# A change to a kernel

A Trainium2 kernel in raw Bass. Each change is traced through the code before it is run; then its result is given, and at the end why.

## The inputs

From the reference program:

~~~python
D_MODEL = 1024
BATCH = 1
SEQ = 256
DEPTH = 1
GLA_HEADS = 4
GLA_DK = 128
GLA_DV = 256
GLA_RANK = 16
GLA_TAU = 16.0
GLA_CHUNK = 64
MOBA_HEADS = 8
MOBA_DH = 64
MOBA_BLOCK = 256
MOBA_TOPK = 3
MOBA_Q_CHUNK = 16
REL_BUCKETS = 32
REL_MAX_DIST = 128
D_FF = 2816
CONV_W = 3
EPS = 1e-6
N_BRANCHES = 2
NEG_INF = -1e30
GLA_QK_W = GLA_HEADS * GLA_DK
GLA_V_W = GLA_HEADS * GLA_DV
MOBA_W = MOBA_HEADS * MOBA_DH
IN_SPLITS = (GLA_QK_W, GLA_QK_W, GLA_V_W, GLA_V_W, GLA_RANK, MOBA_W, MOBA_W, MOBA_W, N_BRANCHES * D_MODEL)
D_IN = 2 * GLA_QK_W + 2 * GLA_V_W + GLA_RANK + 3 * MOBA_W + N_BRANCHES * D_MODEL
D_MIX = D_MODEL
SB_HEADS = 8
SB_HEAD_DIM = 64
SB_WIDTH = SB_HEADS * SB_HEAD_DIM
POOL_WINDOWS = (2, 4, 8, 16)
POOL_GROUPS = len(POOL_WINDOWS)
POOL_WIDTH = D_MIX - SB_WIDTH
POOL_GROUP_DIM = POOL_WIDTH // POOL_GROUPS
IN_PROJ_COLS = 3 * SB_WIDTH + POOL_WIDTH
Q_BLOCK = 128
N_MEM = 256
MEM_HEADS = 4
MEM_HEAD_DIM = D_MODEL // MEM_HEADS
N_EXPERTS = 32
TOP_K = 4
def setup_inputs(seed=0):
    out = dict(first_inputs(seed))
    for name, value in second_inputs(seed + 1).items():
        if name != "x":
            out[name + "_2"] = value
    for name, value in third_inputs(seed + 2).items():
        if name != "x":
            out[name + "_3"] = value
    return out
def setup_inputs(seed=0):
    import zlib
    import numpy as np
    out = dict(_drawn_inputs(seed))
    spreads = {}
    factors = {'g_mem_q_2': 3.033,
     'b_expert_in_2': 5.637,
     'b_expert_out_2': 5.234,
     'l0_ffn1_norm_3': 3.948,
     'l0_a_q_norm_3': 8.0,
     'l0_a_k_norm_3': 8.0,
     'l0_idx_k_norm_3': 4.017,
     'l0_b_q_norm_3': 6.838,
     'l0_b_k_norm_3': 7.09,
     'l0_b_lq1_3': 3.402,
     'l0_b_lk1_3': 4.471,
     'l0_b_subln_3': 5.632,
     'l0_mem_norm_3': 8.0,
     'l0_mem_src_norm_3': 8.0,
     'l0_mem_q_norm_3': 8.0,
     'l0_mem_k_norm_3': 8.0,
     'l0_ffn2_norm_3': 7.668,
     'l1_ffn1_norm_3': 8.0,
     'l1_mix_norm_3': 8.0,
     'l1_c_q_norm_3': 8.0,
     'l1_c_k_norm_3': 8.0,
     'l1_c_rel_bias_3': 2.872,
     'l1_mem_norm_3': 8.0,
     'l1_mem_src_norm_3': 8.0,
     'l1_mem_q_norm_3': 8.0,
     'l1_mem_k_norm_3': 8.0,
     'l1_ffn2_norm_3': 28.255}
    for name, (base, spread) in spreads.items():
        noise = np.random.default_rng([zlib.crc32(name.encode()), seed]).standard_normal(out[name].shape)
        drawn = base * np.exp(spread * noise) if base else spread * noise
        out[name] = jnp.asarray(drawn.astype(out[name].dtype))
    for name, factor in factors.items():
        out[name] = (out[name] * factor).astype(out[name].dtype)
    return out
~~~

## The kernel

This version passes the check below. Parts that the changes do not touch are left out, as marked.

~~~python
import math
from contextlib import ExitStack
import numpy as np
import concourse.bass as bass
from concourse import mybir
F32 = mybir.dt.float32
ALU = mybir.AluOpType
ACT = mybir.ActivationFunctionType
AX_X = mybir.AxisListType.X
P = 128
T = 256
D = 1024
KT = D // P
CH = 4096
SLOTS = 5
NEG = -1e30
FF = 2816
FT = FF // P
# ... lines 19 to 106 left out
def stream_of(a):
# ... lines 108 to 110 left out
    qa, ka, va, ra, alr, qb, kb, vb, gates = np.split(w, np.cumsum([512, 512, 1024, 1024, 16, 512, 512, 512]), 1)
# ... lines 112 to 165 left out
class Banks:
# ... lines 167 to 169 left out
    def begin(self, pe, key, bank):
        n = self.fills[bank]
        if n:
            pe.wait_ge(self.emptied[bank], n)
        self.fills[bank] += 1
        self.of[key] = (bank, n)
        return bank
    def skip(self, bank, times):
        self.fills[bank] += times
    def wait_filled(self, eng, key):
        bank, n = self.of[key]
        eng.wait_ge(self.filled[bank], n + 1)
        return bank
    def wait_emptied(self, eng, key):
        bank, n = self.of[key]
        eng.wait_ge(self.emptied[bank], n + 1)
def build(nc, stream, small_d, const_d, onehot_d, x_d, mem2_d, mem3_d, b_down_d, tables_d, out_d):
    n_chunks = stream.shape[0]
    with ExitStack() as ctx:
        def sb(name, cols, parts=P):
            return ctx.enter_context(nc.sbuf_tensor(f"sb_{name}", [parts, cols], F32))
        W = [sb(f"weights{s}", CH) for s in range(SLOTS)]
        X, H, SQ = sb("x", KT * T), sb("h", KT * T), sb("squares", KT * T)
# ... lines 193 to 197 left out
        ST, SM, REV = sb("stats", 64), sb("softmax_stats", 32), sb("reversal", P)
        NUMS = ctx.enter_context(nc.sbuf_tensor("sb_numbers", [P, 1 + MORE_LOTS], mybir.dt.int32))
        small, const = sb("small", N_SMALL), sb("const", N_CONST)
        PS = [ctx.enter_context(nc.psum_tensor(f"ps{b}", [P, 512], F32)) for b in range(8)]
        sems = {}
        def sem(name):
            if name not in sems:
                sems[name] = ctx.enter_context(nc.semaphore(name))
            return sems[name]
        banks = Banks([sem(f"bank{b}_filled") for b in range(8)], [sem(f"bank{b}_emptied") for b in range(8)])
        loaded = [sem(f"slot{s}_loaded") for s in range(SLOTS + 1)]
# ... lines 209 to 219 left out
        ident, ones, block64 = C("ident"), C("ones"), C("block64")
# ... lines 221 to 228 left out
        MOE_CHUNKS = 6
# ... lines 230 to 237 left out
        def norm_part(eng, name, part):
            eng.wait_ge(sem("norm_results"), norm_number[name] + part + 1)
        def norm_done(eng, name):
            norm_part(eng, name, norm_parts(name) - 1)
# ... lines 242 to 246 left out
        def squares_free(eng, name):
            if name in LATE:
                eng.wait_ge(sem("squares_summed"), LATE[name] + 1)
            elif NORMS[name]["dst"] is None:
                banks.wait_filled(eng, (name, 0))
# ... lines 252 to 267 left out
        for l in ("l0", "l1"):
            if l == "l1":
                late(full("l1_n1", X, gain_of("l1_ffn1_norm"), H))
            late(full(f"{l}_nmix", X, gain_of(f"{l}_mix_norm"), H))
# ... lines 272 to 275 left out
            late(full(f"{l}_nmem", X, gain_of(f"{l}_mem_norm"), H))
            norm(dict(name=f"{l}_nmq", src=Q, n=4, inv=1.0, eps=eps6_m, dst=None))
            both = 16 + ("l0", "l1").index(l)
            norm(dict(name=f"{l}_nmk", src=R, n=4, group=1, mat=ones, inv=1 / 128, eps=eps6,
                      gain=lambda i, both=both: BOTH_GAINS[:, both:both + 1], dst=R))
            late(full(f"{l}_n2", X, gain_of(f"{l}_ffn2_norm"), H))
        norm(dict(name="l0_nik", src=R[:, 4 * T:], n=1, group=1, mat=block64, inv=1 / 64, eps=eps6,
                  gain=lambda i: S("idx_k"), dst=R[:, 4 * T:]))
        norm(dict(name="l0_nsub", src=O[:, 4 * T:], n=4, group=1, mat=ones, inv=1 / 128, eps=eps6,
# ... lines 285 to 313 left out
        def keys(causal, t):
            return slice(t * T, t * T + (P if causal and t == 0 else T))
# ... lines 316 to 324 left out
        def x_added(eng, name):
            for i in range(4):
                x_part_added(eng, name, i)
        def x_part_added(eng, name, i):
            if name in DOWNS:
                banks.wait_emptied(eng, (name, 4 if i < 2 else 3))
            else:
                banks.wait_emptied(eng, (name, i))
# ... lines 333 to 342 left out
        TOP8, ZERO, IDX_W = ST[:, 32:40], ST[:, 56:58], ST[:, 40:56]
# ... lines 344 to 359 left out
        class Lots:
            def __init__(self, tag, filled, emptied, base, loaded, loaded_base, freed):
                self.tag, self.filled, self.emptied, self.base = tag, filled, emptied, base
                self.loaded, self.loaded_base, self.freed = loaded, loaded_base, freed
            def sem(self, name):
                return sem(f"{self.tag}_{name}")
            def fill(self, i, bank, k):
                return i * PAIR_FILLS[bank] + (self.base[bank] + k)
            def wait_filled(self, eng, i, fill):
                eng.wait_ge(self.filled[fill[0]], self.fill(i, *fill) + 1)
            def wait_emptied(self, eng, i, fill):
                eng.wait_ge(self.emptied[fill[0]], self.fill(i, *fill) + 1)
        first_lots = Lots("expert", banks.filled, banks.emptied, [0] * 4, loaded, [0] * (SLOTS + 1), released)
# ... lines 373 to 381 left out
        TOKEN_SUMS, KEPT = [V[:, i * 512:(i + 1) * 512] for i in range(4)], [V[:, (8 + i) * T:(9 + i) * T] for i in range(4)]
        PROJECTED = [("q", 1), ("k", 0), ("k", 1), ("v", 0), ("v", 1)]
# ... lines 384 to 390 stand in the diff
        seven_at, seven_number, combined_number = {}, {}, {}
        DOWN_TILES = [range(4 * c, 4 * c + 4) for c in range(4)] + [range(16, 18), range(18, 22)]
        DOWNS = ["w_down", "l0_ffn1_down", "l0_ffn2_down", "l1_ffn1_down", "l1_ffn2_down"]
# ... lines 394 to 398 left out
        def _(pe):
# ... lines 400 to 405 left out
            def mm(out, lhsT, rhs, start, stop, skip=False):
                ins = pe.matmul(out, lhsT, rhs, start=start, stop=stop, skip_group_check=skip)
                if pending[0]:
                    pending[0] = 0
                    ins.then_inc(released, 1)
                    return None
                return ins
            def next_chunk():
# ... lines 414 to 416 left out
                if c < MOE_FIRST:
                    slot, nth = c % SLOTS, c // SLOTS
# ... lines 419 to 425 stand in the diff
                pending[0] = 1
            def ring_bank(key):
                b = ring[0] % 4
                ring[0] += 1
                return banks.begin(pe, key, b)
            def fm(name, src, chunks, pairs=False, norm=None, between={}):
                for c in range(chunks):
                    w = next_chunk()
                    for u in range(2):
                        b = ring_bank((name, 2 * c + u))
                        for m in range(2):
                            col = m * 256 + u * P if pairs else (2 * u + m) * P
# ... lines 438 to 443 stand in the diff
                        if u:
                            end_chunk()
                        if 2 * c + u in between:
                            between[2 * c + u]()
            def fm_unit(name, src, u, norm=None):
# ... lines 449 to 451 left out
                for m in range(2):
                    col = (2 * (u % 2) + m) * P
                    for k in range(KT):
                        if norm and m == 0 and k % 2 == 0:
                            norm_part(pe, norm, k // 2)
# ... lines 457 to 498 left out
            def tm(name, src, chunks, cols=512, at=0, between={}):
                for c in range(chunks):
                    w = next_chunk()
                    for t in range(2):
                        b = ring_bank((name, 2 * c + t))
                        for k in range(KT):
                            ins = mm(PS[b][:, 0:cols], src[k][:, t * P:(t + 1) * P],
                                     w[:, k * 512 + at:k * 512 + at + cols], k == 0, k == KT - 1)
# ... lines 507 to 511 left out
            def down(name, src, before={}, between={}, ready=lambda k: None):
                n = len(src)
                for i in range(4):
                    banks.begin(pe, (name, i), 4 + i)
                for c in range(-(-n // 4)):
                    w = next_chunk()
                    if c in before:
                        before[c]()
# ... lines 520 to 524 left out
                    for k, m in order:
                        if m == 0:
                            ready(k)
# ... lines 528 to 540 left out
            def late_sums(name):
                b = ring_bank((name, 0))
                pe.wait_ge(sem("squares_summed"), LATE[name] + 1)
                if name == "n_mix":
                    pe.wait_ge(sem("const_loaded"), 16)
                if name != "n_moe":
                    mm(PS[b][:, 0:T], ones, tile(SQ, 0), True, False, True)
                for t in range(2):
                    ins = mm(PS[b][:, T + t:T + t + 1], SQ[:, t * P:(t + 1) * P], ones[:, 0:1],
# ... lines 550 to 568 left out
            def sums(name):
                n = NORMS[name]
                begin_norm(name)
                groups = n["n"] // n["group"]
                for u in range(-(-groups // 2)):
                    b = ring_bank((name, u))
                    for g in range(2 * u, min(2 * u + 2, groups)):
                        for k in range(n["group"]):
                            i = g * n["group"] + k
                            if i % 2 == 0:
                                pe.wait_ge(sem("norm_squares"), squares_number[name] + i // 2 + 1)
                            ins = mm(PS[b][:, (g % 2) * T:(g % 2 + 1) * T], n["mat"],
                                     tile(SQ, g * n["group"] + k), k == 0, k == n["group"] - 1)
                    ins.then_inc(banks.filled[b], 1)
            def softmax(name):
                a = ATT[name]
                n = a["heads"]
                for i in range(n + 3):
                    if i < n:
# ... lines 588 to 590 left out
                        for t in range(2 if biased else 0):
                            cols = keys(causal, t)
# ... lines 593 to 595 left out
                        for t in range(2):
                            qs, ks = a["q"](i, t), a["k"](i)
                            cols = keys(causal, t)
# ... lines 599 to 610 left out
            def softmax_pairs(name, fill=lambda p: None):
                a = ATT[name]
                n = a["heads"] // 2
                for p in range(n + 3):
                    if p < n:
                        bs = [ring_bank((name, "logits", 2 * p + e)) for e in range(2)]
                        for e in range(2):
                            for t in range(2):
                                cols = keys(True, t)
# ... lines 620 to 623 left out
                        for t in range(2):
                            cols = keys(True, t)
# ... lines 626 to 752 left out
            def down_seven(name, ready):
                for c, tiles_ in enumerate(DOWN_TILES):
# ... lines 755 to 758 left out
                    pe.wait_ge(sem(ready), tiles_[-1] + 1)
# ... lines 760 to 970 left out
            fm("qa", h, 1, norm="n_mix", between={0: lambda: late_sums("n_mix")})
# ... lines 972 to 984 left out
            fm("ra", h, 2, between={1: lambda: sums("n_gla")})
# ... lines 986 to 995 left out
            down("w_out", tiles(GATES, 8), ready=lambda k: pe.wait_ge(sem("mixed"), k // 2 + 1))
            begin_norm("n_ffn")
            fm("conv", h, FT // 2, pairs=True, norm="n_ffn",
# ... lines 999 to 1009 left out
            for i in range(8 + 2):
                if i < 8:
                    b = banks.begin(pe, ("sb_z", i), 4 + i % 2)
# ... lines 1013 to 1016 left out
                    if i == 0:
                        norm_done(pe, "n_memkv2")
                    memory_unit("mem2", tiles(SOURCE2, 8), i)
                if 1 <= i <= 8:
                    hh = i - 1
                    b = banks.begin(pe, ("sb_after", hh), 6)
# ... lines 1023 to 1025 left out
                    mm(PS[b][:, P:T], ones, ls[:, T:STICK], False, True, True)
                    mm(PS[b][:, T:STICK], C("later"), ls[:, T:STICK], True, True).then_inc(banks.filled[b], 1)
                if i == 5:
                    pe.wait_ge(sem("pooled"), 1)
                    for u in range(2):
                        b = ring_bank(("w_pool", u))
                        for g in (2 * u, 2 * u + 1):
                            ins = mm(PS[b][:, (g % 2) * T:(g % 2 + 1) * T], S("w_pool", g * P, (g + 1) * P),
                                     tile(POOLED, g), True, True)
                        ins.then_inc(banks.filled[b], 1)
                if i >= 2:
# ... lines 1037 to 1045 stand in the diff
            b = ring_bank("router_bias")
            for half_ in range(2):
                ins = mm(PS[b][:, half_ * 16:half_ * 16 + 16], ones[0:1, :], S("b_router", half_ * 16, half_ * 16 + 16)[0:1, :],
                         True, True)
            ins.then_inc(banks.filled[b], 1)
            norm_done(pe, "n_moe")
            b = ring_bank("router")
            for t in range(2):
                for k in range(KT):
                    ins = mm(PS[b][:, t * E:(t + 1) * E], h[k][:, t * P:(t + 1) * P], S("w_router", k * E, (k + 1) * E),
                             k == 0, k == KT - 1)
# ... lines 1057 to 1071 stand in the diff
            for col, first in ((E, C("upto")), (2 * E, ones)):
# ... lines 1073 to 1078 stand in the diff
                ins = pe.transpose(PS[b][0:E, t * P:(t + 1) * P], GATE_TOK[:, t * E:(t + 1) * E], ident)
            ins.then_inc(banks.filled[b], 1)
            banks.wait_emptied(pe, "gates_turned")
# ... lines 1082 to 1094 left out
            def pair(i, L):
                used = [0]
                def begin(fill):
                    pe.wait_ge(L.emptied[fill[0]], L.fill(i, *fill))
                    return PS[fill[0]]
                def weights():
                    n = used[0]
                    used[0] += 1
                    slot = moe_order[n % MOE_CHUNKS]
                    pe.wait_ge(L.loaded[slot], (i * 2 + (n // MOE_CHUNKS + L.loaded_base[slot] + 1)) * 16)
                    return moe_slots[slot]
                def turn(c):
                    L.wait_emptied(pe, i, MULTIPLIED[c])
                    ps = begin(TURNED[c])
# ... lines 1109 to 1112 left out
                for g, fill in enumerate(GATHERED):
                    ps = begin(fill)
# ... lines 1115 to 1120 left out
                begin(MULTIPLIED[0])
                begin(MULTIPLIED[1])
                for fill in GATHERED:
                    L.wait_emptied(pe, i, fill)
                own = [slice(e * LOT, (e + 1) * LOT) for e in range(2)]
# ... lines 1126 to 1129 left out
                for c in range(4):
                    w = [weights(), weights()]
                    ps = begin(MULTIPLIED[c])
# ... lines 1133 to 1145 left out
                ps = [begin(fill) for fill in RESULT]
# ... lines 1147 to 1169 left out
                ps = begin(GATES_TURNED)
# ... lines 1171 to 1183 left out
            with pe.If(pe.value_load(NUMS[0:1, 0:1]) > LOT):
                for t in range(2):
                    ins = pe.matmul(PS[0][0:E, 0:2], CHOSEN[:, t * E:(t + 1) * E], ones[:, 0:2], start=t == 0, stop=t == 1)
# ... lines 1187 to 1191 left out
                pe.matmul(PS[0][:, 0:MORE_LOTS], ones[0:E, :], MORE_E, start=True, stop=True)
                pe.matmul(PS[0][:, MORE_LOTS:2 * MORE_LOTS], ones[0:E, :], MORE_W, start=True, stop=True
# ... lines 1194 to 1293 left out
        def _(act):
# ... lines 1295 to 1319 left out
            def squares_only(name, ready):
                n = NORMS[name]
                if last_norm[0]:
                    squares_free(act, last_norm[0])
                last_norm[0] = name
                for part in range(norm_parts(name)):
                    ready(act, part)
                    cols = slice(2 * part * T, min(2 * part + 2, n["n"]) * T)
                    if "first" in n:
                        for i in (2 * part, 2 * part + 1):
                            act.activation(tile(SQ, i), tile(n["src"], i), ACT.Square, scale=n["first"]["gain"](i))
                        act.activation(R[:, cols], n["src"][:, cols], ACT.Square).then_inc(sem("norm_squares"), 1)
                    else:
                        act.activation(SQ[:, cols], n["src"][:, cols], ACT.Square).then_inc(sem("norm_squares"), 1)
# ... lines 1334 to 1336 left out
            def roots(name, units=None):
                n = NORMS[name]
                groups = n["n"] // n["group"]
                if name in BY_LOG:
                    logs_and_exps()
                for u in range(-(-groups // 2)) if units is None else units:
                    g = min(2, groups - 2 * u)
                    b = banks.wait_filled(act, (name, u))
                    sums_ = tile(SQ, 2 * u, g)
                    if name not in BY_LOG:
                        act.activation(sums_, PS[b][:, 0:g * T], ACT.Sqrt, bias=n["eps"],
                                       scale=n["inv"]).then_inc(banks.emptied[b], 1)
                        continue
                    link(act.activation(sums_, PS[b][:, 0:g * T], ACT.Ln, bias=n["eps"], scale=n["inv"]))
                    act.activation(sums_, sums_, ACT.Exp, scale=-0.5).then_inc(banks.emptied[b], 1)
            def late_root(name):
                n = NORMS[name]
                b = banks.wait_filled(act, (name, 0))
                cols = slice(T if name == "n_moe" else 0, T if name == "n_memkv2" else T + 2)
# ... lines 1356 to 1364 left out
            def exps(slot, b, causal, factor=None):
                for t in range(2):
                    cols = keys(causal, t)
# ... lines 1368 to 1414 left out
            def x_ready(name):
                return lambda eng, part: x_part_added(eng, name, part)
            def swiglu(l, nth, before):
                name = f"{l}_ffn{nth}"
                squares_only(f"{l}_n{nth}", before)
                late_root(f"{l}_n{nth}")
# ... lines 1421 to 1432 left out
                for c in range(1, BY_SEVEN):
                    g = seven_number[name, c]
                    if c == 2 and "first" in NORMS[f"{l}_n{nth}"]:
                        first_root(f"{l}_n{nth}")
# ... lines 1437 to 1459 left out
            def memory(l, qn, before):
                name = "mem2" if l == "b2" else f"{l}_mem"
                squares_only(qn, before)
                late_root(qn)
                if l != "b2":
                    squares_only(f"{l}_nmq", x_ready(f"{name}_q"))
# ... lines 1466 to 1496 left out
            def memory_gains(l):
                act.wait_ge(sem(f"{l}_mem_loaded"), 16)
                for i in range(KT):
                    act.activation(tile(H, i), tile(H, i), ACT.Identity, scale=S(f"{l}_mem_src_norm", i, i + 1)
# ... lines 1501 to 1507 stand in the diff
                b = banks.wait_filled(act, ("z", t))
                t1 = GLA["T1"][:, t * 512:(t + 1) * 512]
# ... lines 1510 to 1512 left out
            token_factors("n_mix")
# ... lines 1514 to 1529 left out
            squares_only("n_gla", x_ready("gla_o"))
# ... lines 1531 to 1535 left out
            roots("n_gla")
# ... lines 1537 to 1541 left out
            squares_only("n_ffn", x_ready("w_out"))
            late_root("n_ffn")
            for j in range(FT):
                if j in (3, 9):
                    name = {3: "n_memkv2", 9: "n_mem3"}[j]
                    squares_only(name, lambda eng, part: eng.wait_ge(sem(f"{name}_loaded"), 16))
# ... lines 1548 to 1552 left out
                for m in range(2):
                    c = m * FT + j
# ... lines 1555 to 1560 left out
            conv_silu(FT - 1)
            copy(("w_down", 1), PARTIAL[0])
            squares_only("n_mix2", x_ready("w_down"))
# ... lines 1564 to 1569 left out
            for i in range(8 + 1):
# ... lines 1571 to 1583 left out
                if i >= 1:
                    hh = i - 1
                    banks.wait_emptied(act, ("sb_after", hh))
                    d = stick(hh, 0)
# ... lines 1588 to 1596 stand in the diff
            late_root("n_moe")
            token_factors("n_moe")
            def h_tokens(t, u):
# ... lines 1600 to 1609 left out
            def pair(i, L):
                def copy_of(fill, dst, cols=512):
                    L.wait_filled(act, i, fill)
                    act.activation(dst, PS[fill[0]][:, 0:cols], ACT.Copy).then_inc(L.emptied[fill[0]], 1)
# ... lines 1614 to 1625 left out
                copy_of(GATES_TURNED, SPREAD, cols=T)
# ... lines 1627 to 1635 left out
            def before(eng, part):
                banks.wait_filled(eng, ("moe", 3))
                banks.wait_emptied(eng, ("moe", part))
            for l in ("l0", "l1"):
                swiglu(l, 1, before)
                squares_only(f"{l}_nmix", x_ready(f"{l}_ffn1_down"))
# ... lines 1642 to 1644 left out
                squares_only(f"{l}_nq", lambda eng, part: banks.wait_emptied(eng, (f"{l}_q", part)) if part < 2 else
                             eng.wait_ge(sem(f"{l}_q_scaled"), part - 1))
                project_kept(l, 2)
                roots(f"{l}_nq")
                token_factors(f"{l}_nmix")
                project_kept(l, 3)
                squares_only(f"{l}_nk", lambda eng, part: eng.wait_ge(sem(f"{l}_k_scaled"), part + 1))
                project_kept(l, 4, lambda: roots(f"{l}_nk", (0, 1)))
                roots(f"{l}_nk", (2, 3))
                if l == "l0":
                    act.wait_ge(sem("lam_sums"), 1)
                    act.activation(ST[:, 24:26], ST[:, 22:24], ACT.Exp).then_inc(sem("lam_exp"), 1)
                    squares_only("l0_nik", lambda eng, part: banks.wait_emptied(eng, "ik"))
                    roots("l0_nik")
# ... lines 1659 to 1684 left out
                    squares("l0_nsub", lambda eng, part: [banks.wait_emptied(eng, ("diff", "out", 2 * part + q)) for q in range(2)])
# ... lines 1686 to 1689 left out
                squares(f"{l}_nmk", x_ready(f"{l}_mem_k"))
                memory(l, f"{l}_nmem", x_ready(f"{l}_w_out"))
                swiglu(l, 2, x_ready(f"{l}_mem_o"))
                before = x_ready(f"{l}_ffn2_down")
        @block.vector
        def _(dve):
# ... lines 1696 to 1726 left out
            def late_norm(name, x_part, meanwhile=lambda: None):
                n = NORMS[name]
                def add_squares(part):
                    dve.wait_ge(sem("norm_squares"), squares_number[name] + part + 1)
                    if part:
                        if "first" in n:
                            dve.tensor_tensor(tile(R, 0, 2), tile(R, 0, 2), tile(R, 2 * part, 2), ALU.add)
                        link(dve.tensor_tensor(tile(SQ, 0, 2), tile(SQ, 0, 2), tile(SQ, 2 * part, 2), ALU.add))
                for part in range(4):
                    x_part(part)
                    for i in (2 * part, 2 * part + 1):
                        ins = dve.tensor_scalar(tile(n["dst"], i), tile(n["src"], i), n["gain"](i), None, ALU.mult)
                    ins.then_inc(sem("norm_results"), 1)
                    if part:
                        add_squares(part - 1)
                add_squares(3)
                if "first" in n:
                    dve.tensor_tensor(tile(R, 0), tile(R, 0), tile(R, 1), ALU.add)
                    link(dve.tensor_tensor(tile(SQ, 0), tile(SQ, 0), tile(SQ, 1), ALU.add))
                    dve.scalar_tensor_tensor(out=tile(SQ, 0), in0=tile(R, 0), scalar=n["first"]["then"], in1=tile(SQ, 0),
                                             op0=ALU.mult, op1=ALU.add).then_inc(sem("squares_summed"), 1)
                else:
                    dve.tensor_tensor(tile(SQ, 0), tile(SQ, 0), tile(SQ, 1), ALU.add).then_inc(sem("squares_summed"), 1)
                meanwhile()
                banks.wait_emptied(dve, (name, 0))
                cols = slice(T if name == "n_moe" else 0, T + 2)
                dve.reciprocal(RSTD[:, cols], RSTD[:, cols]).then_inc(sem("factors"), 1)
                dve.wait_ge(sem("factors"), LATE[name] + 1)
# ... lines 1755 to 1850 left out
            def combine(name, c):
                slot, nth = seven_at[name, c]
                dve.wait_ge(loaded[slot], 16 * (nth + 1))
# ... lines 1854 to 1864 left out
            def project_combine(l, i):
                part, c = PROJECTED[i]
                slot, nth = seven_at[f"{l}_{part}", c]
                dve.wait_ge(loaded[slot], 16 * (nth + 1))
# ... lines 1869 to 1910 left out
            def down_sums(name, c, acts):
                tiles_ = DOWN_TILES[c]
                half_n = len(tiles_) // 2
                slot, nth = seven_at[name, c]
                dve.wait_ge(loaded[slot], 16 * (nth + 1))
                weights = W[slot][:, 0:len(tiles_) * D].rearrange("p (k n) -> p k n", n=D)
# ... lines 1917 to 1935 left out
            def seven_added(name, scale=1.0):
                quarter = lambda t, n: tile(X, 4 * n, 4).rearrange("p (m t) -> p m t", t=T)[:, :, t * P:(t + 1) * P]
# ... lines 1938 to 1945 left out
                def part(i):
# ... lines 1947 to 1963 left out
                    x_part_added(dve, name, i)
                return part
            def swiglu(l, nth, x_part):
                name = f"{l}_ffn{nth}"
                def prepare():
                    norm_done(dve, f"{l}_n{nth}")
                    sum_tokens()
                    combine(name, 1)
                late_norm(f"{l}_n{nth}", x_part, prepare)
# ... lines 1973 to 1983 left out
                for c in range(1, BY_SEVEN):
# ... lines 1985 to 1989 left out
                    if c == 3 and "first" in NORMS[f"{l}_n{nth}"]:
                        first_norm(f"{l}_n{nth}")
# ... lines 1992 to 2010 left out
            def memory(l, qn, x_part):
                name = "mem2" if l == "b2" else f"{l}_mem"
                late_norm(qn, x_part)
# ... lines 2014 to 2026 left out
            dve.tensor_tensor(BOTH_GAINS[:, 0:8], S("norm_final"), S("g_mix"), ALU.mult)
            dve.tensor_tensor(BOTH_GAINS[:, 8:16], S("g_final"), S("l0_ffn1_norm"), ALU.mult)
# ... lines 2029 to 2035 stand in the diff
            b = banks.wait_filled(dve, "alr")
            dve.tensor_tensor(GLA["ALR"][0:32, :], PS[b][0:32, 0:T], FACTOR[0:32, :], ALU.mult)
# ... lines 2038 to 2046 left out
            for u in range(2):
                banks.wait_emptied(dve, ("cum", u))
                for n in ("qa", "ka"):
# ... lines 2050 to 2061 left out
            for c in range(2):
                part = slice(64 * c, 64 * c + 64)
# ... lines 2064 to 2089 left out
            norm_done(dve, "n_gla")
# ... lines 2091 to 2104 left out
            def convolve(j):
# ... lines 2106 to 2108 left out
                for k, s in ((1, 1), (0, 2)):
                    for m in range(2):
                        c = m * FT + j
# ... lines 2112 to 2120 left out
            late_norm("n_ffn", x_added_part("w_out"))
            for j in range(FT + 1):
                if j < FT:
# ... lines 2124 to 2128 left out
                if j == 8:
                    source_factors("n_memkv2", RSTD_X[:, :])
                if 9 <= j <= 12:
# ... lines 2132 to 2138 stand in the diff
            down_rest("w_down", "conv_act")
            late_norm("n_mix2", seven_added("w_down"))
            scale_units("q2", Q, range(2), 0.125)
# ... lines 2142 to 2164 left out
            for i in range(8 + 2):
                if i < 8:
# ... lines 2167 to 2171 left out
                    sp = stick(i, 2)
                    link(dve.scalar_tensor_tensor(out=sp, in0=PS[b][:, 0:STICK], scalar=0.0, in1=t1, op0=ALU.max, op1=ALU.add))
                    dve.tensor_tensor(ls, sp, C("strict"), ALU.mult).then_inc(sem("sb_stay"), 1)
                    dve.tensor_tensor(t1, PS[b][:, 0:STICK], sp, ALU.subtract).then_inc(banks.emptied[b], 1)
# ... lines 2176 to 2185 left out
                if i == 6:
                    for u in range(2):
                        b = banks.wait_filled(dve, ("w_pool", u))
# ... lines 2189 to 2192 left out
            for u in range(2):
                banks.wait_emptied(dve, ("w_pool", u))
            norm_out("n_pool")
            norm_out("n_sb")
# ... lines 2197 to 2205 left out
            late_norm("n_moe", x_added_part("mem2_o"), router_begin)
# ... lines 2207 to 2331 left out
            for l in ("l0", "l1"):
                swiglu(l, 1, x_part)
                def prepare():
                    norm_done(dve, f"{l}_nmix")
                    sum_tokens([SUMS_AT[l][:, j * 512:(j + 1) * 512] for j in range(4)])
                    project_combine(l, 0)
                late_norm(f"{l}_nmix", seven_added(f"{l}_ffn1_down", 0.5), prepare)
# ... lines 2339 to 2372 left out
                if l == "l0":
# ... lines 2374 to 2399 left out
                    for i in range(4 + 1):
# ... lines 2401 to 2419 left out
                        for m in range(2 if i < 4 else 0):
                            b = banks.wait_filled(dve, ("diff", "logits", i, m))
                            slot = 2 * i + m
                            maxima(b, slot, True)
                            dve.tensor_scalar(stat("nmax", slot), stat("max", slot), -1.0, None, ALU.mult
# ... lines 2425 to 2427 left out
                    for t in range(2):
                        cols = keys(True, t)
                        ins = dve.tensor_tensor(LEFT[:, cols], LEFT[:, cols], SCORE[:, cols], ALU.not_equal)
                    link(ins)
                    for t in range(2):
                        cols = keys(True, t)
                        dve.tensor_scalar(ATT["dsa"]["mask"][:, cols], LEFT[:, cols], -1.0, -NEG, ALU.add, ALU.mult
# ... lines 2435 to 2437 left out
                    norm_done(dve, "l0_nsub")
# ... lines 2439 to 2447 left out
        @block.sync
        def _(sp):
# ... lines 2450 to 2457 stand in the diff
                load(c, c, W[c][:, :])
            whole = MOE_FIRST // SLOTS
            with sp.Fori(1, whole) as i:
                for s in range(SLOTS):
                    sp.wait_ge(released, i * SLOTS + (s + 1 - SLOTS))
                    load(i * SLOTS + s, s, W[s][:, :])
            for c in range(whole * SLOTS, MOE_FIRST):
                sp.wait_ge(released, c - SLOTS + 1)
                load(c, c % SLOTS, W[c % SLOTS][:, :])
            at = lambda n: MOE_FIRST + PAIR_CHUNKS[n][0] * MOE_CHUNKS + PAIR_CHUNKS[n][1]
            for n in range(2 * MOE_CHUNKS):
                slot = moe_order[n % MOE_CHUNKS]
                if n < SLOTS:
                    sp.wait_ge(released, MOE_FIRST + n - SLOTS + 1)
                elif n == SLOTS:
                    x_added(sp, "w_out2")
                else:
                    sp.wait_ge(released, MOE_FIRST + n - MOE_CHUNKS + 1)
                load(at(n), slot, moe_slots[slot][:, :])
            def load_pair(i):
                for n in range(2 * MOE_CHUNKS):
                    slot = moe_order[n % MOE_CHUNKS]
                    sp.wait_ge(released, i * (2 * MOE_CHUNKS) + (MOE_FIRST + n + 1 - MOE_CHUNKS))
                    load(i * (2 * MOE_CHUNKS) + at(n), slot, moe_slots[slot][:, :])
            with sp.Fori(1, LAST_PAIR) as i:
                load_pair(i)
            tail = MOE_FIRST + MOE_CHUNKS * E
            sp.wait_ge(sem("counted"), 1)
            with sp.If(sp.value_load(NUMS[0:1, 0:1]) > LOT):
                sp.wait_ge(sem("more_listed"), 1)
                sp.wait_ge(released, tail - 2 * MOE_CHUNKS)
                sp.sem_inc(more_lots.freed, MOE_CHUNKS)
                with sp.Fori(0, MORE_LOTS // 2) as i:
                    lot_experts = [sp.value_load(NUMS[0:1, bass.ds(i * 2 + (1 + s), 1)], min_val=0, max_val=E - 1)
                                   for s in range(2)]
                    for n, (s, c) in enumerate(PAIR_CHUNKS):
                        slot = moe_order[n % MOE_CHUNKS]
                        sp.wait_ge(more_lots.freed, i * (2 * MOE_CHUNKS) + (n + 1))
                        sp.dma_start(moe_slots[slot][:, :], stream[lot_experts[s] * MOE_CHUNKS + (MOE_FIRST + c)]
                                     ).then_inc(more_lots.loaded[slot], 16)
                sp.wait_ge(more_lots.freed, MOE_CHUNKS * (MORE_LOTS + 1))
            load_pair(LAST_PAIR)
            for s in range(SLOTS):
                j = moe_order.index(s)
                sp.wait_ge(released, tail - MOE_CHUNKS + j + 1)
                load(tail + s, s, W[s][:, :])
            whole = (n_chunks - tail) // SLOTS
            with sp.Fori(1, whole) as i:
                for s in range(SLOTS):
                    sp.wait_ge(released, i * SLOTS + (tail + s + 1 - SLOTS))
                    load(i * SLOTS + (tail + s), s, W[s][:, :])
            for c in range(tail + whole * SLOTS, n_chunks):
                sp.wait_ge(released, c - SLOTS + 1)
# ... lines 2511 to 2517 stand in the diff
                                          (BAND_HEADS, TR[0:BAND_HEADS, 0:512]))):
                banks.wait_emptied(pool, f"tab{i}")
                pool.dma_start(tables_d[i, 0:n, :], src).then_inc(sem("tables_stored"), 16)
            pool.wait_ge(sem("tables_stored"), 48)
            def load_bias(i, n, ready):
                ready()
                dst = A[:, 0:n * 512].rearrange("p (h q k) -> p h q k", h=n, q=2)
                for t in range(2):
# ... lines 2526 to 2533 stand in the diff
            pool.dma_start(SOURCE2, mem2_d).then_inc(sem("n_memkv2_loaded"), 16)
            pool.dma_start(O[:, :], mem3_d).then_inc(sem("n_mem3_loaded"), 16)
            pool.wait_ge(sem("spread_cleared"), 1)
            pool.dma_start(Y_TOK[0:E, :], b_down_d).then_inc(sem("b_down_loaded"), 16)
            for l in ("l0", "l1"):
                n = {"l0": 1, "l1": 2}[l]
                load_bias(n, {"l0": T5_HEADS, "l1": BAND_HEADS}[l],
                          lambda: banks.wait_filled(pool, (f"{l}_ffn1_down", 3)))
# ... lines 2542 to 2548 stand in the diff
    return {
        "stream": stream_of(inputs), "small": small_of(inputs), "const": const, "onehot": onehot,
# ... lines 2551 to 2567 left out
~~~

## The check

Each version is built for the chip and then run in the instruction-level simulator with its race detector on. The run must end, and the outputs must be finite and agree with the reference within bounds. A version can fail by a data race, a semaphore race, a deadlock, NaN or inf, wrong values, a read of memory that it has not written, or a refusal by the build. The simulator fills memory that was never written with NaN and refuses most reads of bytes that still belong to an earlier tile. The race detector takes semaphore waits and drains, with what follows from them, as order. Queue order serves between TensorE's matmuls and transposes, except in the row-tile case below; on another engine it does not order a compute instruction's write after an earlier compute instruction's read, whatever the distance. It also counts as data races, when nothing orders them, two engines on one PSUM bank and 32-partition quadrant, reads included; two matmuls from different row tiles of one tiling mode into one bank and quadrant; and two Pool instructions in which different Q7 cores both read or both write the same 16 partitions, the cores being counted from each operand's start partition. A wait on an engine's compute instruction covers its earlier compute instructions. Most reads of SBUF or PSUM bytes last written under another tensor's name are refused, padding included.

## Change 1, to the kernel above

~~~diff
--- before.py
+++ after.py
@@ -384,7 +384,7 @@
         FOUR_SPARE = [O[:, 0:1024], O[:, 1024:2048], V[:, 2048:3072], EX[:, :]]
         SUMS_AT = {"l0": A[:, 6144:8192], "l1": R[:, 0:2048]}
         PROJECT_KEPT = [TR[:, i * T:(i + 1) * T] for i in range(4)]
-        BY_LOG = ("l0_nq", "l0_nk", "l1_nq", "l1_nk")
+        BY_LOG = ("n_pool", "n_sb", "l0_nq", "l0_nk", "l1_nq", "l1_nk")
         def project_buffers(i):
             return [FOUR_SPARE[(3 * i + j) % 4] for j in range(3)]
         BY_SEVEN = FT // 2
@@ -419,7 +419,10 @@
                 else:
                     slot = (c - moe_end) % SLOTS
                     nth = (c - moe_end) // SLOTS + loads_before_tail[slot]
-                pe.wait_ge(loaded[slot], 16 * (nth + 1))
+                if c == 0:
+                    pe.wait_ge(sem("first_half_loaded"), 16)
+                else:
+                    pe.wait_ge(loaded[slot], 16 * (nth + 1))
                 last_load[0] = (slot, nth)
                 return W[slot]
             def end_chunk():
@@ -438,6 +441,8 @@
                             for k in range(KT):
                                 if norm and c == u == m == 0 and k % 2 == 0:
                                     norm_part(pe, norm, k // 2)
+                                if name == "qa" and c == u == m == 0 and k == 4:
+                                    pe.wait_ge(loaded[0], 16)
                                 ins = mm(PS[b][:, m * T:(m + 1) * T], w[:, k * 512 + col:k * 512 + col + P],
                                          src[k], k == 0, k == KT - 1)
                         ins.then_inc(banks.filled[b], 1)
@@ -1037,9 +1042,10 @@
                     hh = i - 2
                     values("sb", dict(causal=True, dh=64, v=lambda h_, s: V[:, 2048 + s * 512 + 64 * h_:2048 + s * 512 + 64 * h_ + 64]), hh,
                            stick(hh, 3), lambda: pe.wait_ge(sem("sb_w"), hh + 1))
-            sums("n_pool")
+                if i == 8:
+                    sums("n_pool")
             down("w_out2", tiles(O[:, 4 * T:], 4) + tiles(O, 4),
-                 before={0: lambda: norm_done(pe, "n_pool"), 1: lambda: norm_done(pe, "n_sb")},
+                 ready=lambda k: k % 2 == 0 and norm_part(pe, "n_pool" if k < 4 else "n_sb", k % 4 // 2),
                  between={1: lambda: sums("n_sb")})
             memory("b2", "n_memq2", 2)
             begin_norm("n_moe")
@@ -1057,15 +1063,13 @@
                 if t == 0:
                     late_sums("n_moe")
             ins.then_inc(banks.filled[b], 1)
-            for t in range(2):
+            def turned_tokens(t):
                 for u in range(2):
                     b = ring_bank(("h_tok", t, u))
                     for q in range(4):
                         ins = pe.transpose(PS[b][:, q * P:(q + 1) * P], h[4 * u + q][:, t * P:(t + 1) * P], ident)
                     ins.then_inc(banks.filled[b], 1)
-            for i in range(4):
-                b = banks.begin(pe, ("moe", i), 4 + i)
-                mm(PS[b][:, 0:1], ones, ZERO[:, 0:1], True, False, True)
+            turned_tokens(0)
             pe.wait_ge(sem("chosen"), 2)
             b = ring_bank("places")
             mm(PS[b][:, 0:E], C("upto"), CHOSEN[:, 0:E], True, True)
@@ -1073,6 +1077,10 @@
                 mm(PS[b][:, col:col + E], ones, CHOSEN[:, 0:E], True, False)
                 ins = mm(PS[b][:, col:col + E], first, CHOSEN[:, E:2 * E], False, True)
             ins.then_inc(banks.filled[b], 1)
+            turned_tokens(1)
+            for i in range(4):
+                b = banks.begin(pe, ("moe", i), 4 + i)
+                mm(PS[b][:, 0:1], ones, ZERO[:, 0:1], True, False, True)
             pe.wait_ge(sem("gates_ready"), 2)
             b = ring_bank("gates_turned")
             for t in range(2):
@@ -1501,7 +1509,7 @@
                                    ).then_inc(sem(f"{l}_mem_scaled"), 1)
             def memory_values(l, t):
                 copy_scaled((f"{l}_mem_v", t), V[:, 2048 + t * 512:2048 + (t + 1) * 512], TOKEN_FACTOR_M[t])
-            squares_only("n_mix", lambda eng, part: eng.wait_ge(sem("x_loaded"), 16))
+            squares_only("n_mix", lambda eng, part: eng.wait_ge(sem("x_loaded"), 16 * (1 + part // 2)))
             act.wait_ge(sem("const_loaded"), 16)
             late_root("n_mix")
             for t in range(2):
@@ -1588,9 +1596,10 @@
                     act.activation(d, d, ACT.Exp).then_inc(sem("sb_exp"), 1)
                     if hh >= 1:
                         copy_out("sb", dict(dh=64, out=lambda h_: half(O, 0, h_)), hh - 1)
-            squares_only("n_pool", x_ready("w_pool"))
+                if i == 7:
+                    squares_only("n_pool", x_ready("w_pool"))
+            roots("n_pool")
             copy_out("sb", dict(dh=64, out=lambda h_: half(O, 0, h_)), 7)
-            roots("n_pool")
             squares("n_sb", lambda eng, part: [banks.wait_emptied(eng, ("sb", "out", 4 * part + h_)) for h_ in range(4)])
             memory("b2", "n_memq2", x_ready("w_out2"))
             squares_only("n_moe", x_ready("mem2_o"))
@@ -2029,7 +2038,7 @@
             for i, l in enumerate(("l0", "l1")):
                 ins = dve.tensor_tensor(BOTH_GAINS[:, 16 + i:17 + i], S(f"{l}_mem_q_norm"), S(f"{l}_mem_k_norm"), ALU.mult)
             link(ins)
-            late_norm("n_mix", lambda part: dve.wait_ge(sem("x_loaded"), 16))
+            late_norm("n_mix", lambda part: dve.wait_ge(sem("x_loaded"), 16 * (1 + part // 2)))
             scale_units("qa", Q, range(2))
             dve.wait_ge(sem("const_loaded"), 16)
             dve.wait_ge(sem("small_loaded"), 16)
@@ -2132,7 +2141,7 @@
                     source_norm("n_memkv2", j - 9)
                 if j == 14:
                     source_factors("n_mem3", RSTD_M)
-                if j == FT - 1:
+                if j == FT - 5:
                     down_sums("w_down", 0, "conv_act")
                 if j:
                     convolve(j - 1)
@@ -2450,8 +2459,10 @@
             def load(c, slot, dst):
                 sp.dma_start(dst, stream[c]).then_inc(loaded[slot], 16)
             sp.dma_start(small[:, 0:ALL_GAINS], small_d[:, 0:ALL_GAINS]).then_inc(sem("gains_loaded"), 16)
-            sp.dma_start(X[:, :], x_d).then_inc(sem("x_loaded"), 16)
-            load(0, 0, W[0][:, :])
+            sp.dma_start(X[:, 0:4 * T], x_d[:, 0:4 * T]).then_inc(sem("x_loaded"), 16)
+            sp.dma_start(W[0][:, 0:CH // 2], stream[0][:, 0:CH // 2]).then_inc(sem("first_half_loaded"), 16)
+            sp.dma_start(X[:, 4 * T:], x_d[:, 4 * T:]).then_inc(sem("x_loaded"), 16)
+            sp.dma_start(W[0][:, CH // 2:], stream[0][:, CH // 2:]).then_inc(loaded[0], 16)
             sp.dma_start(const[:, :], const_d).then_inc(sem("const_loaded"), 16)
             sp.dma_start(small[:, ALL_GAINS:], small_d[:, ALL_GAINS:]).then_inc(sem("small_loaded"), 16)
             for c in range(1, SLOTS):
@@ -2511,7 +2522,7 @@
                 load(c, (c - tail) % SLOTS, W[(c - tail) % SLOTS][:, :])
         @block.gpsimd
         def _(pool):
-            pool.wait_ge(sem("x_loaded"), 16)
+            pool.wait_ge(sem("x_loaded"), 32)
             pool.dma_start(REV[:, :], onehot_d[:, 2 * TAB:2 * TAB + P]).then_inc(sem("onehot_loaded"), 16)
             pool.dma_start(A[:, 0:3 * TAB], onehot_d).then_inc(sem("onehot_loaded"), 16)
             for i, (n, src) in enumerate(((MIX_HEADS, EX[0:MIX_HEADS, 0:512]), (T5_HEADS, EX[0:T5_HEADS, 512:1024]),
@@ -2526,8 +2537,11 @@
                     src = bass.AP(tensor=tables_d.tensor, offset=i * 16 * TAB + P - P * t, ap=[[1, P], [TAB, n], [1, T]])
                     pool.dma_start(dst[:, :, t, :], src).then_inc(sem(f"bias{i}_loaded"), 16)
             def store():
-                pool.dma_start(out_d, X[:, :]).then_inc(sem("stored"), 16)
-                pool.wait_ge(sem("stored"), 16)
+                for part in (0, 2):
+                    x_part_added(pool, "l1_ffn2_down", part)
+                    cols = slice(part * 2 * T, (part + 2) * 2 * T)
+                    pool.dma_start(out_d[:, cols], X[:, cols]).then_inc(sem("stored"), 16)
+                pool.wait_ge(sem("stored"), 32)
             load_bias(0, MIX_HEADS, lambda: [banks.wait_filled(pool, "tab2")])
             for i in range(4):
                 banks.wait_filled(pool, ("w_out", i))
@@ -2542,7 +2556,6 @@
                 for key in [("iq", 0), ("iq", 1)] if l == "l0" else [("l1_v", "common", 1)]:
                     banks.wait_filled(pool, key)
                 pool.dma_start(H[:, :], mem3_d).then_inc(sem(f"{l}_mem_loaded"), 16)
-            x_added(pool, "l1_ffn2_down")
             store()
 def arrays_of(inputs):
     const, onehot = constants()
~~~

### Trace

1. The hunks in order.
- `BY_LOG` gains `n_pool` and `n_sb`, so `roots` takes Ln then Exp on SQ.
- `next_chunk` waits `first_half_loaded` for c == 0 and `loaded[slot]` otherwise.
- `fm` adds a wait on `loaded[0]` at qa, k == 4.
- `sums("n_pool")` moves into the loop at i == 8; `down("w_out2")` takes `ready` instead of `before`.
- The token transposes are split into `turned_tokens(0)` and `(1)` around "places"; the four `("moe", i)` fills on banks 4 to 7 move later.
- ScalarE and VectorE wait `x_loaded` at `16 * (1 + part // 2)`.
- `squares_only("n_pool")` moves to i == 7, and `roots("n_pool")` moves before the last `copy_out`.
- `down_sums("w_down", 0)` moves from j = 21 to j = 17.
- SP splits the X load and the W[0] load into halves.
- Pool waits `x_loaded` at 32, and `store` writes two halves.

2. `BY_LOG`: `link(act.activation(sums_, PS[b]..., ACT.Ln, ...))`, then `act.activation(sums_, sums_, ACT.Exp, scale=-0.5).then_inc(banks.emptied[b], 1)`. This gives one `emptied` increment per unit, as on the Sqrt path. exp(-0.5 ln v) is already the inverse root, so the consumer must skip its reciprocal. `norm_out` is left out, so whether it tests `BY_LOG` cannot be read here; `l0_nq` is already such a norm.

3. W[0] halves: chunk 0 has k stride 512 and CH // 2 = 2048, so k = 0..3 lie in columns 0..2047 and k = 4..7 in 2048..4095. For c = u = m = 0 the wait at k == 4 precedes the first read of the second half. The other m and u follow it on the in-order PE queue. `first_half_loaded` has one DMA and one threshold, 16. `loaded[0]` gets 16 from the second half only, and its next load, c = 5, sits behind `sp.wait_ge(released, ...)`, which needs `end_chunk` of chunk 0, past that wait. Each `loaded[0]` threshold therefore has one possible meeting increment. This hunk is sound.

4. Does the X load get the same care? The writers are
`sp.dma_start(X[:, 0:4 * T], x_d[:, 0:4 * T]).then_inc(sem("x_loaded"), 16)` and
`sp.dma_start(X[:, 4 * T:], x_d[:, 4 * T:]).then_inc(sem("x_loaded"), 16)`.
Between them on SP stands only the W[0] first-half DMA, with no wait. Both X DMAs are in flight together and both raise one semaphore, to a total of 32.

5. The waits: `squares_only("n_mix", lambda eng, part: eng.wait_ge(sem("x_loaded"), 16 * (1 + part // 2)))`. Norm parts cover two tiles each and `late_norm` runs four: part 0 → 16, part 1 → 16, part 2 → 32, part 3 → 32. Part 0 reads X columns 0..511 and part 1 columns 512..1023, the bytes of the first DMA. VectorE's `late_norm("n_mix", ...)` uses the same thresholds.

6. Can 16 be reached without the first DMA being complete? The Trainium skill's DMA page says each participating SDMA engine raises the semaphore separately, that completion is not FIFO per issuing engine, and that two DMAs sharing one semaphore can satisfy an earlier threshold with the later DMA's increments. It advises one semaphore per in-flight transfer. With 128 partitions each DMA uses 16 engines: 10 increments from the first and 6 from the second make 16 while six engines' partitions of X are still unwritten. The wait at 16 can thus be met by different increments, and nothing printed orders the second DMA after that wait. Issue order on SP is not completion order. Is there an intermediate wait that separates them? The SP lines are printed in full and contain none.

7. The consequence on data: ScalarE's Square and VectorE's gain multiply of parts 0 and 1 read X without proven order after the first DMA's write. The semaphore ambiguity itself is the more direct complaint; the unordered read follows from it. Waits at 32, including Pool's `pool.wait_ge(sem("x_loaded"), 32)`, need both DMAs whole and are sound.

8. Remaining places. `n_pool` at i == 8: VectorE empties `w_pool` at its i == 6, ScalarE squares at i == 7, and PE sums at i == 8 after issuing `sb_after` 7, which ScalarE's i == 8 needs. `roots("n_pool")` waits on those sums, with no printed dependence on `values` of head 7. No cycle shows. Whether SQ is otherwise occupied during that loop is not printed.

9. `down("w_out2")` `ready`: k = 0, 2 wait `n_pool` parts 0, 1; k = 4, 6 wait `n_sb` parts 0, 1. `k % 4 // 2` yields 0 and 1. `between={1: ...}` issues `sums("n_sb")`; the exact place inside `down` is left out, but chunk 0 covers k = 0..3 and chunk 1 begins at k = 4. If `between[1]` ran after chunk 1, k = 4 would wait for sums not yet issued; the previous `before={1: norm_done(n_sb)}` had the same need at chunk 1, so the call must come before chunk 1's wait for `n_sb`. The unseen line decides it, and no fault is claimed.

10. MoE order: router, two token banks and places fill four ring slots; `turned_tokens(1)` reuses earlier ones after they are emptied. ScalarE's `h_tokens` calls are left out, so their order against "places" is not fully visible. Banks 4 to 7 are still taken through `banks.begin`.

11. `down_sums` at j = 17 needs w_down's first chunk. The conv has 11 chunks of two units; with five slots, that chunk needs about the seventh conv chunk released, units 12 and 13, well before 17. Its four `conv_act` tiles are early too. It closes on the printed counts.

12. `store`: `x_part_added` for a name in `DOWNS` waits key 4 for part 0 and key 3 for part 2. Columns are 0..4T and 4T..8T. `stored` is awaited only at 32, so its shared semaphore is harmless, unlike `x_loaded`.

13. Weighing: the `x_loaded` threshold of 16 with two unordered 16-increment DMAs is structural, holds on every schedule, and sits at the start of the kernel. The doubts in steps 2, 8, 9 and 10 rest on unseen lines and come later. The forecast is a semaphore race on `x_loaded`, with a data race on X as its companion.

Verdict before the run: it fails with a semaphore race (chance of passing: 10 in 100).

### Result

The version failed with a semaphore race.

~~~text
SemaphoreRace: DVE (I-11233) waits for semaphore $189 x_loaded >= 16, which can be met by SP (I-15486) (incremented it to 16) and also by SP (I-15488) (incremented it to 32): on hardware the wait may pass after either.
~~~

## Trying a fix

Step 6 found it. DVE's wait in `late_norm("n_mix", ...)` for `x_loaded` ($189) >= 16 can be met by SP's I-15486, which takes it to 16, or I-15488, which takes it to 32. Each X half needs its own semaphore; step 5's ScalarE wait has the same slip.

~~~diff
--- before.py
+++ after.py
@@ -1510,5 +1510,5 @@
             def memory_values(l, t):
                 copy_scaled((f"{l}_mem_v", t), V[:, 2048 + t * 512:2048 + (t + 1) * 512], TOKEN_FACTOR_M[t])
-            squares_only("n_mix", lambda eng, part: eng.wait_ge(sem("x_loaded"), 16 * (1 + part // 2)))
+            squares_only("n_mix", lambda eng, part: eng.wait_ge(sem("x_loaded" if part < 2 else "x_rest_loaded"), 16))
             act.wait_ge(sem("const_loaded"), 16)
             late_root("n_mix")
@@ -2039,5 +2039,5 @@
                 ins = dve.tensor_tensor(BOTH_GAINS[:, 16 + i:17 + i], S(f"{l}_mem_q_norm"), S(f"{l}_mem_k_norm"), ALU.mult)
             link(ins)
-            late_norm("n_mix", lambda part: dve.wait_ge(sem("x_loaded"), 16 * (1 + part // 2)))
+            late_norm("n_mix", lambda part: dve.wait_ge(sem("x_loaded" if part < 2 else "x_rest_loaded"), 16))
             scale_units("qa", Q, range(2))
             dve.wait_ge(sem("const_loaded"), 16)
@@ -2462,5 +2462,5 @@
             sp.dma_start(X[:, 0:4 * T], x_d[:, 0:4 * T]).then_inc(sem("x_loaded"), 16)
             sp.dma_start(W[0][:, 0:CH // 2], stream[0][:, 0:CH // 2]).then_inc(sem("first_half_loaded"), 16)
-            sp.dma_start(X[:, 4 * T:], x_d[:, 4 * T:]).then_inc(sem("x_loaded"), 16)
+            sp.dma_start(X[:, 4 * T:], x_d[:, 4 * T:]).then_inc(sem("x_rest_loaded"), 16)
             sp.dma_start(W[0][:, CH // 2:], stream[0][:, CH // 2:]).then_inc(loaded[0], 16)
             sp.dma_start(const[:, :], const_d).then_inc(sem("const_loaded"), 16)
@@ -2523,5 +2523,6 @@
         @block.gpsimd
         def _(pool):
-            pool.wait_ge(sem("x_loaded"), 32)
+            pool.wait_ge(sem("x_loaded"), 16)
+            pool.wait_ge(sem("x_rest_loaded"), 16)
             pool.dma_start(REV[:, :], onehot_d[:, 2 * TAB:2 * TAB + P]).then_inc(sem("onehot_loaded"), 16)
             pool.dma_start(A[:, 0:3 * TAB], onehot_d).then_inc(sem("onehot_loaded"), 16)
~~~

Each X semaphore now has one DMA and one threshold, 16, so no other printed increment can meet a wait. Parts 0 and 1 read the first half, parts 2 and 3 the second, and Pool awaits both. The patch takes one more semaphore, whose total is not printed. The larger risk is a fault hidden so far in the `n_pool` moves, the `BY_LOG` entries or the token order, which rest on left-out lines. Chance of passing: 77 in 100.

The patched version passed the check.

The pass confirms that the printed patch removes the race and that no further fault shows in this check; the patched version was not run on a chip. It cures the fault: each X half has its own semaphore, awaited at its full 16. Both loads stay in flight together, and the split is kept at the price of one more semaphore. The other hunks passed only together and are not proven singly.

## Why change 1 failed

A threshold below the total of two in-flight DMAs on one semaphore names neither DMA. The message reports this for `x_loaded`, and the Trainium skill's DMA page supports the rule: the engines finish independently, and stale reads were observed on trn2, so a chip is at risk too (not run here). Before change 1 the lines were protected by a single X DMA behind `x_loaded`.

The trace in hindsight. The forecast before the run was right. Steps 4 to 6 decided it and hold.

Step 10 is false where it says "router, two token banks and places fill four ring slots". `late_sums("n_moe")` also calls `ring_bank((name, 0))` after the router's first half, so these are five fills, and "places" already returns to the router's bank.

Steps 2, 8, 9 and 10 rested on left-out lines, and most of the body of `down_sums` in step 11 is left out too. The patched version keeps all those edits and passes, which settles these doubts for the check. The companion data race on X in steps 7 and 13 was not reported.

To carry over. When several DMAs share a semaphore, as after a split, look at every wait below the full total: unless the increments that it does not count are ordered after the wait, or after the increments that it counts, give each DMA its own semaphore or wait for the whole sum.
